# A change to a kernel

A Trainium2 kernel in Tile. Each change is traced through the code before it is run; then its result is given, and at the end why.

## The inputs

From the reference program:

~~~python
D_MODEL = 1024
BATCH = 1
SEQ = 128
DEPTH = 2
DEC_BATCH = 1
DEC_SEQ = 512
PAST_LEN = 256
GRID_W = 64
D_FF = 2816
N_MOD = 9
NORM_EPS = 1e-6
CHUNK = 128
D_SSM = 256
SSM_HEADS = 4
SSM_HEAD_DIM = 64
SSM_STATE = 128
SSM_GROUPS = 2
SSM_CONV = 3
SSM_CONV_CH = D_SSM + 2 * SSM_GROUPS * SSM_STATE
SSM_IN = D_SSM + SSM_CONV_CH + 2 * SSM_HEADS
D_HY = 256
HY_ORDER = 2
HY_CONV = 3
HY_BANDS = 16
HY_EMB = 1 + 2 * HY_BANDS
HY_HIDDEN = 64
HY_FAST_DECAY = 0.3
HY_SLOW_DECAY = 1.5
HY_TARGET = 1e-2
HY_IN = (HY_ORDER + 1) * D_HY
HY_FILT = 2 * HY_ORDER * D_HY
D_RET = 256
RET_HEADS = 4
RET_HEAD_DIM = 64
RET_IN = 4 * D_RET
ATT_HEADS = 4
ATT_KV_HEADS = 2
HEAD_DIM = 64
D_ATT = ATT_HEADS * HEAD_DIM
ATT_IN = D_ATT + 2 * ATT_KV_HEADS * HEAD_DIM
WINDOW = 128
ATT_BLOCK = 128
ROPE_BASE = 10000.0
D_MIX = D_SSM + D_HY + D_RET + D_ATT
D_IN = SSM_IN + HY_IN + RET_IN + ATT_IN
kernel_name = 'hybrid_ssd_hyena_retention_swa_prefix_trunk'
~~~

The reference program's inputs, by name, type and shape:

~~~text
x_prompt: float32 [1, 128, 1024]
x_sample: float32 [1, 512, 1024]
cache_k: float32 [1, 2, 256, 2, 64]
cache_v: float32 [1, 2, 256, 2, 64]
state_ssd: float32 [1, 2, 2, 4, 128, 64]
state_ret: float32 [1, 2, 2, 4, 64, 64]
c: float32 [1, 1024]
c_ctx: float32 [1024]
w_mod: float32 [2, 1024, 9216]
b_mod: float32 [2, 9216]
norm_w: float32 [2, 3, 1024]
ffn_w_in: float32 [2, 2, 1024, 5632]
ffn_w_out: float32 [2, 2, 2816, 1024]
mix_w_in: float32 [2, 1024, 3336]
mix_w_out: float32 [2, 1024, 1024]
ssd_conv_w: float32 [2, 3, 768]
ssd_conv_b: float32 [2, 768]
ssd_dt_bias: float32 [2, 2, 4]
ssd_a_log: float32 [2, 2, 4]
ssd_d: float32 [2, 4]
ssd_norm_w: float32 [2, 256]
hy_conv_w: float32 [2, 3, 768]
hy_conv_b: float32 [2, 768]
hy_w1: float32 [2, 33, 64]
hy_b1: float32 [2, 64]
hy_w2: float32 [2, 64, 64]
hy_b2: float32 [2, 64]
hy_w3: float32 [2, 64, 1024]
hy_freq: float32 [2, 64]
hy_bias: float32 [2, 2, 256]
ret_decay_logit: float32 [2, 2, 4]
ret_gn_w: float32 [2, 256]
attn_q_norm: float32 [2, 64]
attn_k_norm: float32 [2, 64]
attn_sink: float32 [2, 4]
~~~

## The kernel

This version passes the check below. Parts that the changes do not touch are left out, as marked.

~~~python
import math
from contextlib import ExitStack, contextmanager
import numpy as np
import concourse.bass as bass
import concourse.tile as tile
from concourse import mybir
from concourse.masks import make_identity
F32 = mybir.dt.float32
F32R = mybir.dt.float32r
AF = mybir.ActivationFunctionType
ALU = mybir.AluOpType
AX = mybir.AxisListType
PSUM = bass.MemoryType.PSUM
ADD, SUB, MUL, MAX, MIN, POW = ALU.add, ALU.subtract, ALU.mult, ALU.max, ALU.min, ALU.pow
NL = 2
# ... lines 16 to 22 stand in the diff
class PCols:
    def __init__(self):
        self.n = 0
        for name, w in (
            ("norm_w", 24), ("b_mod", 72), ("ssd_cw", 18), ("ssd_cb", 6), ("hy_cw", 18), ("hy_cb", 6),
            ("ssd_nw", 2), ("gn_w", 2), ("dt_bias", 1), ("hy_b1", 1), ("hy_b2", 1), ("hy_fr", 1),
            ("a_log", 8), ("d_skip", 4), ("sink", 4), ("dlog", 8), ("dlog2", 4),
        ):
            setattr(self, name, slice(self.n, self.n + w))
# ... lines 32 to 36 left out
class Trunk:
    def __init__(self, ctx, tc, I, O, tap=None):
        self.ctx, self.tc, self.nc, self.I, self.O = ctx, tc, tc.nc, I, O
        self.tap = tap or (lambda name, ap: None)
    def tt(self, out, a, b, op):
        self.nc.vector.tensor_tensor(out, a, b, op=op)
    def ts(self, out, a, s1, op0, s2=None, op1=None):
        if s2 is None:
            self.nc.vector.tensor_scalar(out, a, s1, None, op0=op0)
        else:
            self.nc.vector.tensor_scalar(out, a, s1, s2, op0=op0, op1=op1)
    def stt(self, out, a, s, b, op0, op1):
        self.nc.vector.scalar_tensor_tensor(out, a, s, b, op0=op0, op1=op1)
    def act(self, out, in_, f, **k):
# ... lines 51 to 71 stand in the diff
        n = int(np.prod(shape))
        t = t[:, :n]
        if len(shape) == 2:
            t = t.rearrange("p (a b) -> p a b", a=shape[0])
        elif len(shape) == 3:
            t = t.rearrange("p (a b c) -> p a b c", a=shape[0], b=shape[1])
        elif len(shape) == 4:
            t = t.rearrange("p (a b c d) -> p a b c d", a=shape[0], b=shape[1], c=shape[2])
        return t
    def small(self, shape, tag, bufs=2, dt=F32):
        return self.sp.tile(shape, dt, tag=tag, name=tag, bufs=bufs)
    def rsqrt(self, out, in_, scale):
        n = in_.shape[0]
        w = int(np.prod(in_.shape[1:]))
        v = self.small([128, 8], "rsq", bufs=4)
        self.ts(v[:n, :w], in_, scale, MUL, EPS, ADD)
        self.nc.gpsimd.tensor_tensor(out, v[:n, :w], self.mhalf[:n, :w], op=POW)
    def setup(self):
        tc, nc, ctx, I = self.tc, self.nc, self.ctx, self.I
        pool = lambda name, bufs=1, **k: ctx.enter_context(tc.tile_pool(name=name, bufs=bufs, **k))
        self.cp = cp = pool("const")
        self.sp = pool("small", 2)
# ... lines 94 to 100 stand in the diff
        self.ones = cp.tile([128, 128], F32, name="ones")
        nc.gpsimd.memset(self.ones, 1.0)
        self.mhalf = cp.tile([128, 8], F32, name="mhalf")
        nc.gpsimd.memset(self.mhalf, -0.5)
        self.sel = cp.tile([128, 2], F32, name="sel")
        self.dma(self.sel, I["sel"])
        cond = cp.tile([128, 8, 2], F32, name="cond")
        self.dma(cond, I["cond"])
        self.cs = cp.tile([128, 8, 32], F32, name="cs")
        nc.gpsimd.memset(self.cs, 0.0)
        self.act(self.cs[:, :, 0:2], cond, AF.Silu)
        self.par = []
        for li in range(NL):
            t = cp.tile([128, PC.n], F32, name=f"par{li}")
# ... lines 115 to 122 stand in the diff
    def ring(self, name, n=640, dt=F32):
        return self.ringp.tile([128, n], dt, tag="ring", name=name)
    def xnew(self):
        t = [self.ring(f"x{m}") for m in range(8)]
        self.x = [[t[m][:, 320 * g : 320 * g + 320] for g in range(2)] for m in range(8)]
    def xload(self, src, behind=False):
        for g in range(2):
            for m in range(8):
                i = self.nc.sync.dma_start(out=self.x[m][g], in_=src[m, :, g * 320 : (g + 1) * 320])
                if behind:
                    self.tc.keep_in_program_order(i)
    def xspill(self, li, g):
        if g == 0:
# ... lines 136 to 143 stand in the diff
        self.dma(self.amask, I["amask"])
        self.rope = cp.tile([128, 2, 4, 64], F32, name="rope")
        self.dma(self.rope, I["rope"])
        self.lag = cp.tile([128, 2, 128], F32, name="lag")
        self.dma(self.lag, I["lag"])
        self.ramp = cp.tile([128, 4], F32, name="ramp")
        self.dma(self.ramp, I["ramp"])
    @contextmanager
    def tmp(self):
        with self.tc.tile_pool(name="tmp", bufs=2, side="right", reuse_waits="tile") as self.tp:
            yield
    def modulation_start(self, li, idx, pool, blocks=range(4)):
        pm = self.par[li]
        for cb in blocks:
            cb += 4 * idx
            ps = self.mx(256)
            for kh in range(2):
                raw = pool.tile([128, 1024], F32, tag="wms", name="wms", bufs=WMS)
                self.dma(raw, self.I["wmod"][cb, kh])
                for kt in range(4):
                    self.mm(ps[32 * kt : 32 * kt + 32, :], self.cs[:, kh * 4 + kt, :],
                            raw[:, kt * 256 : (kt + 1) * 256], start=kh == 0, stop=kh == 1)
            row = pool.tile([128, 256], F32, tag="modrow", name="modrow", bufs=2)
            self.acopy(row, ps)
            p2 = self.mx(2, 2)
            for i in range(2):
                self.mm(p2[:, i, :], row[:, i * 128 : (i + 1) * 128], self.sel)
            b = pm[:, PC.b_mod][:, 2 * cb : 2 * cb + 2]
            self.tt(self.mod[li][:, 2 * cb : 2 * cb + 2, :], p2, b.unsqueeze(2).to_broadcast([128, 2, 2]), ADD)
            self.mod_finish(li, idx, 2 * cb - 8 * idx, 2)
    def mod_finish(self, li, idx, first, count):
        pm = self.par[li]
        m = self.mod[li][:, 8 * idx + first : 8 * idx + first + count, :]
        n, what = divmod(idx, 3)
        if what == 1:
            nw = pm[:, PC.norm_w][:, 8 * n + first : 8 * n + first + count].unsqueeze(2).to_broadcast([128, count, 2])
            self.stt(self.sc[li][:, n, first : first + count], m, 1.0, nw, ADD, MUL)
        elif what == 2:
            self.ts(self.gate[li][:, n, first : first + count], m, 1.0 if n == 1 else 0.5, MUL)
    def condb_start(self, pool):
        cb = pool.tile([128, 2, 1024], F32, name="condb", bufs=1)
        for j in range(4):
            row = self.ring("condrow")[:1, :512]
            self.dma(row, self.I["condr"][j : j + 1])
            ps = self.mx(512)
            self.mm(ps, self.ones[0:1, :], row)
            self.act(cb[:, j // 2, 512 * (j % 2) : 512 * (j % 2) + 512], ps, AF.Silu)
        return cb
    def modulation(self, todo, pool, tiles=range(8), bufs=2, pin=False, cb=None):
        nc = self.nc
        if cb is None:
            cb = pool.tile([128, 2, 1024], F32, name="condb", bufs=1)
            self.dma(cb, self.I["condb"])
            self.act(cb, cb, AF.Silu)
        for li, idx in todo:
            for mt in tiles:
                mt += 8 * idx
                raw = pool.tile([128, 1024], F32, tag="wm", name="wm", bufs=bufs)
                self.dma(raw, self.I["wmodT"][li, mt])
                for st in range(2):
                    junk = pool.tile([128, 1024], mybir.dt.bfloat16, tag="wmj", name="wmj", bufs=1)
                    i = self.modpiece(junk, raw, cb[:, st], self.mod[li][:, mt, st : st + 1])
                    if pin:
                        self.tc.keep_in_program_order(i)
                        if st == 0:
                            yield
                self.tt(self.mod[li][:, mt], self.mod[li][:, mt],
# ... lines 211 to 215 left out
                yield
    def modpiece(self, junk, raw, cb, out):
        return self.nc.vector.tensor_tensor_reduce(junk, raw, cb, 1.0, 0.0, op0=MUL, op1=ADD, accum_out=out)
    def norm_stats(self, g, adder, pin):
        s = self.tp.tile([128, 320], F32, tag="nsum", name="nsum", bufs=2)
        for m in range(8):
            if m == 0:
                self.act(s, self.x[m][g], AF.Square)
            else:
                sq = self.tp.tile([128, 320], F32, tag="nt", name="nsq", bufs=2)
                self.act(sq, self.x[m][g], AF.Square)
                adder.tensor_tensor(s, s, sq, op=ADD)
        ps = self.mx(8)
        for j in range(5):
            i = self.mm(ps[:64, j : j + 1], s[:, 64 * j : 64 * j + 64], self.ones[:, 0:1])
            if pin:
# ... lines 232 to 266 stand in the diff
            self.mm(ps, wh, h, start=k == 0, stop=False)
# ... lines 268 to 351 stand in the diff
        self.ts(a, ps, b, ADD, fr, MUL)
        magic = 12582912.0
        self.ts(k, a, 1.0 / (2.0 * math.pi), MUL, magic, ADD)
        self.ts(k, k, magic, SUB)
        for c in TWO_PI:
            self.stt(a, k, -c, a, MUL, ADD)
        self.ts(a, a, 3.1415925, MIN, -3.1415925, MAX)
        self.act(a, a, AF.Sin)
    def load_tables(self, pool, names=("fe", "fo", "ie")):
        I = self.I
# ... lines 362 to 369 left out
    def filters(self, layers):
        nc, I = self.nc, self.I
        out = {}
        with self.tc.tile_pool(name="filt", bufs=1, reuse_waits="tile") as p:
# ... lines 374 to 384 left out
            for li in layers:
# ... lines 386 to 390 left out
                for L, f0 in ((512, 128), (128, 0)):
                    ps = self.mx(L)
                    self.mm(ps[:64], W1[li], feats[:, f0 : f0 + L])
# ... lines 394 to 396 left out
                    self.mm(ps[:64], W2[li], h1[:64])
# ... lines 398 to 401 left out
                    nt = L // 128
                    for o in range(2):
                        w3 = p.tile([65, 512], F32, tag="w3", name="w3", bufs=1)
                        self.dma(w3, I["hy_w3"][li, o])
                        S = [p.tile([128, 4, 256], F32, tag=f"pm{j}", name=f"pm{j}")[:, :nt] for j in range(2)]
                        for t in range(nt):
                            if L == 512:
                                e, i = divmod(t, 2)
# ... lines 410 to 413 left out
                            self.mm(ps.rearrange("p a b -> p (a b)"), tok, w3)
                            hw = p.tile([128, 2, 256], F32, tag="hw", name="hw", bufs=1)
                            wt = win[:, t if L == 512 else 4]
                            self.tt(hw, ps, wt.unsqueeze(1).to_broadcast([128, 2, 256]), MUL)
                            if t == 0:
                                nc.vector.memset(hw[0:1, 1], 0.0)
                            self.tt(S[0][:, t], hw[:, 0], hw[:, 1], ADD)
                            self.tt(S[1][:, t], hw[:, 0], hw[:, 1], SUB)
                        if L == 512:
                            for c in range(2):
                                for kt in range(2):
                                    kout = p.tile([128, 2, 256], F32, tag="kout", name="kout")
                                    ps = self.mx(2, 256)
                                    for eo, tb in ((0, tab["fe"]), (1, tab["fo"])):
                                        for i in range(2):
                                            self.mm(ps[:, eo], tb[:, c, i, kt * 128 : (kt + 1) * 128], S[c][:, eo * 2 + i],
                                                    start=i == 0, stop=i == 1)
                                    ev = p.tile([128, 256], F32, tag="kev", name="kev", bufs=1)
                                    self.act(ev, ps[:, 0], AF.Copy, scale=1.0 / 512)
                                    self.stt(kout[:, 0], ps[:, 1], 1.0 / 512, ev, MUL, ADD)
                                    if c == 0:
                                        self.stt(kout[:, 1], ps[:, 1], -1.0 / 512, ev, MUL, ADD)
                                    else:
                                        self.stt(kout[:, 1], ps[:, 1], 1.0 / 512, ev, MUL, SUB)
                                    for hc in range(2):
                                        self.dma(ks[o, hc, :, c, :, kt], kout[:, :, hc * 128 : hc * 128 + 128])
                        else:
                            ps = self.mx(2, 256)
                            for c in range(2):
                                self.mm(ps[:, c], tab["c"][:, c], S[c][:, 0])
                            kco = p.tile([128, 2, 256], F32, tag="kout", name="kco")
# ... lines 445 to 461 stand in the diff
        w = self.wload(self.I["mixin"][li, i], 1024)
# ... lines 463 to 471 stand in the diff
        if ncw < CACT[silu]:
            self.act(o, pad[:, 1:642], AF.Identity, scale=W(1), bias=pm[:, cb][:, ncw : ncw + 1])
        else:
            self.ts(o, pad[:, 1:642], W(1), MUL, pm[:, cb][:, ncw : ncw + 1], ADD)
        self.stt(o, pad[:, 0:641], W(0), o, MUL, ADD)
        self.stt(o, pad[:, 2:643], W(2), o, MUL, ADD)
        if silu:
            self.act(o, o, AF.Silu)
        return u
    def hyena(self, li, U, ks, kc):
        nc = self.nc
        Y = U[2]
        with self.tc.tile_pool(name="hy", bufs=1, side=SIDES["hy"], reuse_waits="tile") as p:
            tab = self.load_tables(p)
            for o in range(2):
# ... lines 487 to 490 left out
                self.acopy(vt, pt.rearrange("p a b -> p (a b)"))
# ... lines 492 to 494 left out
                for c in range(2):
                    self.mm(pf[:, c], tab["c"][:, c], vt)
                y = p.tile([128, 2, 256], F32, tag="A", name="cy")
                t = p.tile([128, 2, 256], F32, tag="B", name="ct")
                self.tt(t, pf, kk, MUL)
                self.tt(y[:, 0], t[:, 0], t[:, 1], SUB)
# ... lines 501 to 504 left out
                for h in range(2):
                    for c in range(2):
                        self.mm(pi[:, h], y[:, c, h * 128 : h * 128 + 128], tab["c"][:, 2 + c], start=c == 0, stop=c == 1)
# ... lines 508 to 510 left out
            for o in range(2):
                for h in range(2):
                    src = U[o][h][:, 129:641].rearrange("p (s two) -> p two s", two=2)
                    pt = self.mx(4, 128)
                    for e in range(2):
                        for i in range(2):
                            self.tr(pt[:, 2 * e + i], src[:, e, 128 * i : 128 * i + 128])
                    vt = p.tile([128, 4, 128], F32, tag="vt", name="vt", bufs=2)
                    self.acopy(vt, pt)
# ... lines 520 to 522 left out
                    for c in range(2):
                        pf = self.mx(2, 2, 128)
                        for eo, tb in ((0, tab["fe"]), (1, tab["fo"])):
                            for kt in range(2):
                                for i in range(2):
                                    self.mm(pf[:, eo, kt], tb[:, c, i, kt * 128 : (kt + 1) * 128], vt[:, 2 * eo + i],
# ... lines 529 to 538 left out
                    a = p.tile([128, 2, 2, 128], F32, tag="A", name="A", bufs=1)
                    b = p.tile([128, 2, 2, 128], F32, tag="B", name="B", bufs=1)
# ... lines 541 to 573 left out
    def ssd(self, li, UZ, UX, UB, UC, dtw):
        nc, I, O, pm = self.nc, self.I, self.O, self.par[li]
        Y = UZ
        with self.tc.tile_pool(name="ssd", bufs=1, side=SIDES["ssd"], reuse_waits="tile") as p:
# ... lines 578 to 584 left out
            raw = sm([128, 40], "raw")
# ... lines 586 to 653 left out
            def out1(c):
# ... lines 655 to 658 left out
                EE = []
# ... lines 660 to 672 left out
                M = EE[0]
# ... lines 674 to 715 left out
            st = {}
# ... lines 717 to 722 left out
    def retention(self, li, UQ, UK, UV, UG):
        nc, I, O, pm = self.nc, self.I, self.O, self.par[li]
        Y = UG
        with self.tc.tile_pool(name="ret", bufs=1, side=SIDES["ret"], reuse_waits="tile") as p:
# ... lines 727 to 779 left out
            def out1(c):
                o = 128 * c
                M = sm([128, 2, 2, 128], "M", 2)
# ... lines 783 to 828 left out
            st = {}
# ... lines 830 to 835 left out
    def attention(self, li, UQ, UK, UV):
        nc, I, O, pm = self.nc, self.I, self.O, self.par[li]
        Y = UQ
        with self.tc.tile_pool(name="att", bufs=1, side=SIDES["att"], reuse_waits="tile") as p:
# ... lines 840 to 888 left out
            def scores(c):
# ... lines 890 to 894 left out
                lo, hi = 128 * blocks[0][0], 128 * blocks[-1][0] + 128
                h1 = min(hi, 512)
                mx = self.small([128, 4], "amx")
                sums = self.small([128, 4], "asum", 3)
                mx2 = self.small([128, 4], "amx2")
                sc = [sm([128, 640], "sc", SCB) for h in range(4)]
                for h in range(4):
# ... lines 902 to 915 left out
                    if hi > 512:
                        right = self.mx(128)
# ... lines 918 to 920 left out
                if hi > 512:
                    self.tt(mx, mx, mx2, MAX)
                self.tt(mx, mx, pm[:, PC.sink], MAX)
                neg = self.small([128, 4], "aneg")
                self.ts(neg, mx, -1.0, MUL)
                es = self.small([128, 4], "aes")
                self.tt(es, pm[:, PC.sink], neg, ADD)
                for h in range(4):
                    self.act(sc[h][:, lo:hi], sc[h][:, lo:hi], AF.Exp, bias=neg[:, h : h + 1], accum_out=sums[:, h : h + 1])
                self.act(es, es, AF.Exp)
                self.tt(sums, sums, es, ADD)
                nc.vector.reciprocal(sums, sums)
                return sc, sums, blocks
            def values(c, sc, sums, blocks):
# ... lines 935 to 938 left out
                for h in range(4):
                    kv = h // 2
                    pT = sm([128, 5, 128], "pT", 2)
                    p1 = self.mx(n1, 128)
                    for i in range(n1):
                        b = blocks[i][0]
                        self.tr(p1[:, i], sc[h][:, 128 * b : 128 * b + 128])
                    if h % 2:
                        self.acopy(pT[:, 0:n1], p1)
                    else:
                        nc.vector.tensor_copy(pT[:, 0:n1], p1)
                    if nb > 4:
                        p2 = self.mx(128)
                        b = blocks[4][0]
                        self.tr(p2, sc[h][:, 128 * b : 128 * b + 128])
                        self.acopy(pT[:, 4], p2)
                    for i, (_, src) in enumerate(blocks):
                        v = UV[:, 128 * src : 128 * src + 128] if src >= 0 else cv[:, -1 - src]
                        self.mm(po[:, h], pT[:, i], v[:, 64 * kv : 64 * kv + 64], start=i == 0, stop=i == nb - 1)
                ov = sm([128, 4, 64], "o", 2)
                self.tt(ov, po, sums.unsqueeze(2).to_broadcast([128, 4, 64]), MUL)
# ... lines 960 to 963 left out
                for h in range(2):
                    self.acopy(Y[h][:, o : o + 128], pt[:, h])
# ... lines 966 to 970 left out
            prev = None
            for c in range(5):
                st = scores(c)
                if prev is not None:
                    values(c - 1, *prev)
                prev = st
# ... lines 977 to 982 stand in the diff
        hy = [[self.conv_unit(li, 2 * j + h, PC.hy_cw, PC.hy_cb, 2 * j + h, False) for h in range(2)] for j in range(3)]
        if FPOS[li] == 3:
            kern.update(self.filters([li]))
        YH = self.hyena(li, hy, *kern[li])
        Y = list(YH)
        for name in ORDER:
            if name == "ssd":
                UZ = [self.mix_unit(li, 6 + h, AF.Silu) for h in range(2)]
# ... lines 991 to 1000 stand in the diff
                ur = [self.mix_unit(li, 14 + j, AF.Silu if j >= 6 else AF.Identity) for j in range(8)]
                y = self.retention(li, ur[0:2], ur[2:4], ur[4:6], ur[6:8])
            else:
                ua = [self.mix_unit(li, 22 + j) for j in range(4)]
                y = self.attention(li, ua[0:2], ua[2], ua[3])
# ... lines 1006 to 1011 stand in the diff
                for a, b, st in GCOLS[g]:
                    o = 320 * g + a + (off if st else 0)
                    src = Y[k][:, o : o + b - a]
                    self.acopy(self.hh[k][g][:, a:b], src)
                    self.tt(self.hl[k][g][:, a:b], src, self.hh[k][g][:, a:b].bitcast(F32), SUB)
        self.xnew()
        self.xload(self.xd, XB)
        for part, ks in enumerate(MPARTS[:-1]):
            for k in ks:
                split(k)
            nk = len(ks)
            per = max(1, 8 // nk)
            for b in range(8 // per):
                hi, lo = self.wload(I[f"mixout{part}"][li, b], per * nk * 128)
                for m in range(per):
                    for g in range(2):
                        ps = self.mmp.tile([128, 512], F32, tag="mm", name="mm")[:, :320]
                        self.mm3(ps, [(hi[:, j * 128 : (j + 1) * 128], lo[:, j * 128 : (j + 1) * 128],
                                       self.hh[k][g], self.hl[k][g]) for j, k in enumerate(ks, m * nk)])
                        self.accumulate(li, 1, per * b + m, g, ps)
        for k in MPARTS[-1]:
            split(k)
        with self.tmp():
            ws = [self.wload(I[f"mixout{len(MPARTS) - 1}"][li, b], 1024) for b in range(2)]
            for g in range(2):
                for m in range(8):
                    if g and m == NPOS:
                        next(done, None)
                    ps = self.mmp.tile([128, 512], F32, tag="mm", name="mm")[:, :320]
                    parts = []
                    for k in range(2):
                        b, j = divmod(m * 2 + k, 8)
                        parts.append((ws[b][0][:, j * 128 : (j + 1) * 128], ws[b][1][:, j * 128 : (j + 1) * 128],
                                      self.hh[6 + k][g], self.hl[6 + k][g]))
                    self.mm3(ps, parts)
                    self.accumulate(li, 1, m, g, ps)
                if g:
                    next(done, None)
                done = after_group(g)
                next(done, None)
            next(done, None)
# ... lines 1053 to 1055 left out
    def run(self):
        self.setup()
        with self.tc.tile_pool(name="start", bufs=2, side="right", reuse_waits="tile") as p, self.tmp():
# ... lines 1059 to 1061 left out
            norms = [self.norm(0, 0, g, nc.vector, True) for g in range(2)]
            scale = self.modulation([(0, 1)], p, tiles=range(4, 8), bufs=SMB, cb=cb)
            shift = self.modulation([(0, 0)], p, tiles=range(2 * SPE, 8), bufs=SMB, cb=cb)
            for j in range(2 + SPE):
                self.modulation_start(0, 1 if j < 2 else 0, p, range(j % 2, j % 2 + 1) if j < 4 else range(j - 2, j - 1))
                for gen in (scale, scale) if j < 2 else (shift,):
                    next(gen, None)
                for g in range(2):
                    if j == SORD[g] or j == SORD[2 + g]:
# ... lines 1071 to 1103 stand in the diff
            self.mix(li, kern, n2)
            for m in range(8):
                for g in range(2):
                    self.tap(f"x2_{li}_{m}_{g}", self.x[m][g])
            if li + 1 < NL:
# ... lines 1109 to 1114 stand in the diff
MPARTS = (0, 1, 2, 3, 4, 5), (6, 7)
FPOS = (0, 0)
# ... lines 1117 to 1124 stand in the diff
RATES = 1.5, 1.0, 1.0, 1.0
# ... lines 1126 to 1139 stand in the diff
    c = np.ascontiguousarray
    r = {}
    x = np.concatenate([a["x_prompt"][0], a["x_sample"][0]], axis=0)
    r["xT"] = c(x.T.reshape(8, 128, 640))
    cond = np.stack([a["c_ctx"], a["c"][0]], axis=0)
# ... lines 1145 to 1151 left out
    r["ffnin"] = c(w.transpose(0, 1, 5, 4, 3, 2, 6).reshape(NL, 2, 44, 128, 1024))
    w = a["ffn_w_out"].reshape(NL, 2, 22, 128, 8, 128).transpose(0, 1, 4, 3, 2, 5)
    r["ffnoutA"] = c(w[:, :, :, :, :KMAIN].reshape(NL, 2, 8, 128, KMAIN * 128))
    w = w[:, :, :, :, KMAIN:].transpose(0, 1, 2, 4, 3, 5).reshape(NL, 2, 3, 8, 128, 128)
    r["ffnoutB"] = c(w.transpose(0, 1, 2, 4, 3, 5).reshape(NL, 2, 3, 128, 1024))
# ... lines 1157 to 1164 left out
    first = {"ssd": 0, "ret": 512, "att": 768}
    rows = np.concatenate([np.arange(256, 512)] + [np.arange(first[n], first[n] + 256) for n in ORDER])
    w = a["mix_w_out"][:, rows, :].reshape(NL, 8, 128, 8, 128)
    for part, ks in enumerate(MPARTS):
# ... lines 1169 to 1213 left out
    up = (i[:, None] <= i[None, :]).astype(f)
    r["tri"] = c(np.stack([up, up.T], axis=1))
    left = np.where(i[None, :] >= i[:, None], 0, NEG).astype(f)
    right = np.where(i[None, :] <= i[:, None], 0, NEG).astype(f)
# ... lines 1218 to 1252 left out
    ws = wins[1].reshape(256, 2, 256).transpose(1, 0, 2).reshape(4, 128, 256)
# ... lines 1254 to 1259 left out
def build(tc, I, O, tap=None):
    with ExitStack() as ctx:
        Trunk(ctx, tc, I, O, tap).run()
def kernel(**inputs):
# ... lines 1264 to 1267 left out
    I = {k: nc.dram_tensor(f"in_{k}", v.shape, mybir.dt.from_np(v.dtype), kind="ExternalInput").ap()
# ... lines 1269 to 1278 left out
~~~

## The check

Each version is built for the chip and then run in the instruction-level simulator with its race detector on. The run must end, and the outputs must be finite and agree with the reference within bounds. A version can fail by a data race, a semaphore race, a deadlock, NaN or inf, wrong values, a read of memory that it has not written, or a refusal by the build. The simulator fills memory that was never written with NaN and refuses most reads of bytes that still belong to an earlier tile. Tile gives a tile its slot at its first write; tiles of one tag take their slots in the order in which the code first writes them, while other ready work may be reordered; a deadlock over slots is found when the kernel is built. The race detector takes semaphore waits and drains, with what follows from them, as order. Queue order serves between TensorE's matmuls and transposes, except in the row-tile case below; on another engine it does not order a compute instruction's write after an earlier compute instruction's read, whatever the distance. It also counts as data races, when nothing orders them, two engines on one PSUM bank and 32-partition quadrant, reads included; two matmuls from different row tiles of one tiling mode into one bank and quadrant; and two Pool instructions in which different Q7 cores both read or both write the same 16 partitions, the cores being counted from each operand's start partition. A wait on an engine's compute instruction covers its earlier compute instructions. Most reads of SBUF or PSUM bytes last written under another tensor's name are refused, padding included.

## Change 1, to the kernel above

~~~diff
--- before.py
+++ after.py
@@ -16,7 +16,7 @@
 EPS = 1e-6
 NEG = -1.0e30
 GCOLS = ((0, 128, 0), (128, 320, 1)), ((0, 320, 1),)
-FFN_CHUNKS = (6, 5, 4, 4, 3)
+FFN_CHUNKS = (4, 4, 4, 4, 3, 3)
 KMAIN = 19
 def coff(c):
     return 0 if c == 0 else 129 + 128 * (c - 1)
@@ -51,21 +51,20 @@
         self.nc.scalar.activation(out, in_, f, **k)
     def acopy(self, out, in_):
         self.nc.scalar.copy(out, in_)
-    def ccopy(self, out, in_):
-        if CGACT:
-            self.acopy(out, in_)
-        else:
-            self.nc.vector.tensor_copy(out, in_)
     def dma(self, out, in_):
         self.nc.sync.dma_start(out=out, in_=in_)
-    def mm(self, out, lhsT, rhs, start=True, stop=True):
-        return self.nc.tensor.matmul(out, lhsT=lhsT, rhs=rhs, start=start, stop=stop)
+    def mm(self, out, lhsT, rhs, start=True, stop=True, **k):
+        return self.nc.tensor.matmul(out, lhsT=lhsT, rhs=rhs, start=start, stop=stop, **k)
     def tr(self, out, in_):
         n = in_.shape[0]
         b = in_.base_partition()
         self.nc.tensor.transpose(out, in_, self.ident[b : b + n, b : b + n])
     def mx(self, *shape):
-        t = self.mxp.tile([128, 512], F32, tag="mx", name="mx")
+        self.turn = (self.turn + 1) % 5
+        if self.wide and self.turn >= 3:
+            t = self.xtp.tile([128, 512], F32, tag="xt", name="mx")
+        else:
+            t = self.mxp.tile([128, 512], F32, tag="mx", name="mx")
         return self.shaped(t, shape)
     @staticmethod
     def shaped(t, shape):
@@ -94,7 +93,9 @@
         self.wp = pool("w", 3)
         self.ringp = pool("ring", NB)
         self.mmp = pool("mmp", 3, space=PSUM)
-        self.mxp = pool("mxp", 5, space=PSUM)
+        self.xtp = pool("xtp", 2, space=PSUM)
+        self.mxp = pool("mxp", 3, space=PSUM)
+        self.turn, self.wide = 0, False
         self.drp = pool("dr", 1, space=bass.MemoryType.DRAM)
         self.ident = cp.tile([128, 128], F32, name="ident")
         make_identity(nc, self.ident)
@@ -115,8 +116,11 @@
             self.dma(t, I["par"][li])
             self.par.append(t)
         self.xnew()
-        self.hw = [[cp.tile([128, 8, 322 if g == 0 else 320], F32R, name=f"h{p}{g}") for g in range(2)] for p in "hl"]
-        self.hh, self.hl = ([[self.hw[p][g][:, m, 0:320] for g in range(2)] for m in range(8)] for p in range(2))
+        self.H0 = [cp.tile([128, 4, 2, 320], F32R, name=f"h0{p}") for p in "hl"]
+        self.HX = [cp.tile([128, 4, 320], F32R, name=f"hx{p}") for p in "hl"]
+        self.H3 = [cp.tile([128, 4, 320], F32R, name=f"h3{p}") for p in "hl"]
+        self.hh, self.hl = ([[self.H0[p][:, m % 4, m // 4], (self.HX, self.H3)[m // 4][p][:, m % 4]] for m in range(8)]
+                            for p in range(2))
         self.mod = [cp.tile([128, 72, 2], F32, name=f"mod{li}") for li in range(NL)]
         self.sc = [cp.tile([128, 3, 8, 2], F32, name=f"sc{li}") for li in range(NL)]
         self.gate = [cp.tile([128, 3, 8, 2], F32, name=f"gate{li}") for li in range(NL)]
@@ -136,8 +140,8 @@
             self.xd = self.drp.tile([8, 128, 640], F32, name=f"xd{li}")
         for m in range(8):
             self.dma(self.xd[m, :, g * 320 : (g + 1) * 320], self.x[m][g])
-    def setup_mix(self):
-        cp, nc, I = self.cp, self.nc, self.I
+    def setup_mix(self, cp):
+        I = self.I
         self.tri = cp.tile([128, 2, 128], F32, name="tri")
         self.dma(self.tri, I["tri"])
         self.amask = cp.tile([128, 640], F32, name="amask")
@@ -232,35 +236,68 @@
                 self.tc.keep_in_program_order(i)
         rs = self.small([64, 5], "nrs")
         self.rsqrt(rs, ps[:64, 0:5], 1.0 / 1024)
-        dg = self.tp.tile([64, 5, 64], F32, tag="ndg", name="ndg", bufs=1)
+        dg = self.tp.tile([128, 320], F32, tag="nt", name="ndg", bufs=2)[:64].rearrange("p (a b) -> p a b", a=5)
         self.tt(dg, self.ident[:64, :64].unsqueeze(1).to_broadcast([64, 5, 64]),
                 rs.unsqueeze(2).to_broadcast([64, 5, 64]), MUL)
         pb = self.mx(320)
         self.mm(pb, self.ones[:64, :], dg.rearrange("p a b -> p (a b)"))
         return pb
-    def shifts(self, li, n):
-        sh = self.mod[li][:, 24 * n : 24 * n + 8, :]
-        self.acopy(self.hw[0][0][:, :, 320:322], sh)
-        self.tt(self.hw[1][0][:, :, 320:322], sh, self.hw[0][0][:, :, 320:322].bitcast(F32), SUB)
+    def normed(self, li, n, g, j, pb):
+        t = self.ring("hb").rearrange("p (a b) -> p a b", a=2)
+        for i in range(2):
+            m = j + 4 * i
+            self.tt(t[:, i], self.x[m][g], pb, MUL)
+            for a, b, st in GCOLS[g]:
+                self.act(t[:, i, a:b], t[:, i, a:b], AF.Identity, scale=self.sc[li][:, n, m, st : st + 1],
+                         bias=self.mod[li][:, 24 * n + m, st : st + 1])
+        return t
+    def split(self, hi, lo, t):
+        self.acopy(hi, t)
+        self.tt(lo, t, hi.bitcast(F32), SUB)
     def norm(self, li, n, g, adder=None, pin=False):
         pb = self.norm_stats(g, adder or self.nc.gpsimd, pin)
         yield
-        for m in range(0, 8, 2):
-            t = self.tp.tile([128, 2, 320], F32, tag="nx", name="nx", bufs=NXB)
-            for i in range(2):
-                for a, b, st in GCOLS[g]:
-                    self.stt(t[:, i, a:b], self.x[m + i][g][:, a:b], self.sc[li][:, n, m + i, st : st + 1], pb[:, a:b], MUL, MUL)
-            hi = self.hw[0][g][:, m : m + 2, 0:320]
-            self.acopy(hi, t)
-            self.tt(self.hw[1][g][:, m : m + 2, 0:320], t, hi.bitcast(F32), SUB)
-    def wload(self, src, n):
+        kept = []
+        for j in range(4):
+            t = self.normed(li, n, g, j, pb)
+            if g == 0:
+                self.split(self.H0[0][:, j], self.H0[1][:, j], t)
+            else:
+                if n == 1:
+                    self.split(self.HX[0][:, j], self.HX[1][:, j], t[:, 0])
+                self.split(self.H3[0][:, j], self.H3[1][:, j], t[:, 1])
+                if n != 1:
+                    kept.append(t)
+                    if not pin:
+                        self.sums(j, t)
+        if pin and g:
+            yield
+            for j in range(4):
+                self.sums(j, kept[j])
+    def sums(self, j, t):
+        b = lambda p, i: self.H0[p][:, j, i].bitcast(F32)
+        q = self.ring("hq").rearrange("p (a b) -> p a b", a=2)
+        r = self.ring("hr").rearrange("p (a b) -> p a b", a=2)
+        self.tt(r[:, 0], t[:, 0], b(0, 0), SUB)
+        self.tt(r[:, 0], r[:, 0], b(1, 0), SUB)
+        self.tt(q[:, 0], t[:, 0], t[:, 1], SUB)
+        self.split(self.HX[0][:, j], self.HX[1][:, j], r[:, 0])
+        self.tt(q[:, 1], t[:, 1], r[:, 0], SUB)
+        self.split(self.T[0][:, j, 0:2], self.T[1][:, j, 0:2], q)
+        self.tt(r[:, 1], b(0, 1), q[:, 1], SUB)
+        self.tt(r[:, 1], r[:, 1], b(1, 1), ADD)
+        self.split(self.T[0][:, j, 2], self.T[1][:, j, 2], r[:, 1])
+    @contextmanager
+    def factors(self):
+        with self.tc.tile_pool(name="fac", bufs=1, side="left", reuse_waits="tile") as p:
+            self.T = [p.tile([128, 4, 3, 320], F32R, name=f"t{q}") for q in "hl"]
+            yield
+    def rawload(self, src, n):
         raw = self.wp.tile([128, 1024], F32, tag="raw", name="raw", bufs=RB)[:, :n]
         self.dma(raw, src)
-        hi = self.wp.tile([128, 1024], F32R, tag="hi", name="hi", bufs=WB)[:, :n]
-        lo = self.wp.tile([128, 1024], F32R, tag="lo", name="lo", bufs=WB)[:, :n]
-        self.acopy(hi, raw)
-        self.tt(lo, raw, hi.bitcast(F32), SUB)
-        return hi, lo
+        return raw
+    def wload(self, src, n):
+        return self.wsplit(self.rawload(src, n))
     def mm3(self, ps, parts):
         last = len(parts) - 1
         for k, (wh, wl, h, l) in enumerate(parts):
@@ -268,84 +305,146 @@
             self.mm(ps, wh, l, start=False, stop=False)
             self.mm(ps, wl, h, start=False, stop=k == last)
     def unit(self, w, g, M=128):
-        n = 322 if g == 0 else 320
-        ps = self.mmp.tile([128, 512], F32, tag="mm", name="mm")[:M, :n]
+        ps = self.mmp.tile([128, 512], F32, tag="mm", name="mm")[:M, :320]
         hi, lo = w
         self.mm3(ps, [(hi[:, k * M : (k + 1) * M], lo[:, k * M : (k + 1) * M],
-                       self.hw[0][g][:, k, :n], self.hw[1][g][:, k, :n]) for k in range(8)])
+                       self.hh[k][g], self.hl[k][g]) for k in range(8)])
         return ps
+    def wsplit(self, t):
+        n = int(np.prod(t.shape[1:]))
+        hi = self.wp.tile([128, 1024], F32R, tag="hi", name="hi", bufs=WB)[:, :n]
+        lo = self.wp.tile([128, 1024], F32R, tag="lo", name="lo", bufs=WB)[:, :n]
+        self.acopy(hi, t)
+        self.tt(lo, t, hi.bitcast(F32), SUB)
+        return hi, lo
+    def factor(self, which):
+        if which in ("B11", "B21"):
+            return [[self.H0[p][:, j, which == "B21"] for p in range(2)] for j in range(4)]
+        if which in ("B22", "T1"):
+            return [[(self.H3 if which == "B22" else self.HX)[p][:, j] for p in range(2)] for j in range(4)]
+        return [[self.T[p][:, j, ("T3", "T2", "T4").index(which)] for p in range(2)] for j in range(4)]
+    def product(self, ps, w, half, which, first, last):
+        for j, (h, l) in enumerate(self.factor(which)):
+            c = slice(512 * half + 128 * j, 512 * half + 128 * j + 128)
+            k = {} if first else {"skip_group_check": True}
+            self.mm(ps, w[0][:, c], h, start=first and j == 0, stop=False, **k)
+            self.mm(ps, w[0][:, c], l, start=False, stop=False, **k)
+            self.mm(ps, w[1][:, c], h, start=False, stop=j == 3, **k)
     def accumulate(self, li, n, m, g, ps):
         for a, b, st in GCOLS[g]:
             xs = self.x[m][g][:, a:b]
             self.stt(xs, ps[:, a:b], self.gate[li][:, n, m, st : st + 1], xs, MUL, ADD)
+    def quad(self, li, w, f, sp, mp, halves, ahead=None):
+        nc = self.nc
+        gate, up = ahead or (self.rawload(self.I["ffnin"][li, w, 2 * f + i], 1024) for i in range(2))
+        a11, a12, a21, a22 = gate[:, :512], gate[:, 512:], up[:, :512], up[:, 512:]
+        sa = sp.tile([128, 2, 512], F32, tag="sa", name="sa", bufs=1)
+        sb = sp.tile([128, 2, 512], F32, tag="sb", name="sb", bufs=SB)
+        add = lambda o, a, b, op: nc.gpsimd.tensor_tensor(o, a, b, op=op)
+        ab = self.wsplit(gate)
+        add(sa[:, 0], a21, a11, SUB)
+        add(sb[:, 0], a21, a22, ADD)
+        add(sa[:, 1], sb[:, 0], a11, SUB)
+        add(sb[:, 1], a12, sa[:, 1], SUB)
+        new = lambda pool, tag, name: pool.tile([128, 512], F32, tag=tag, name=name)[:, :320]
+        A, B, C = new(self.mmp, "mm", "mm"), new(self.xtp, "xt", "mb"), new(self.xtp, "xt", "mc")
+        sg = mp.tile([128, 640], F32, tag="sg", name="sg", bufs=2)
+        gu = mp.tile([128, 640], F32, tag="gu", name="gu", bufs=2)
+        def copied(ps, name):
+            t = mp.tile([128, 320], F32, tag="cp", name=name, bufs=3)
+            self.acopy(t, ps)
+            return t
+        self.product(B, ab, 1, "B21", True, True)
+        self.product(A, ab, 0, "B11", True, False)
+        p1 = copied(A, "p1")
+        self.tt(sg[:, :320], B, p1, ADD)
+        self.act(sg[:, :320], sg[:, :320], AF.Silu)
+        wa = self.wsplit(sa.rearrange("p a b -> p (a b)"))
+        self.product(C, wa, 0, "T3", True, False)
+        p7 = copied(C, "p7")
+        yield
+        w4 = self.wsplit(a22)
+        self.product(A, wa, 1, "T2", False, False)
+        q = copied(A, "q")
+        self.product(C, w4, 0, "T4", False, True)
+        self.tt(gu[:, :320], C, q, ADD)
+        self.tt(gu[:, :320], gu[:, :320], sg[:, :320], MUL)
+        gh = self.ring("gh", 640, F32R)
+        gl = self.ring("gl", 640, F32R)
+        if halves:
+            self.split(gh[:, :320], gl[:, :320], gu[:, :320])
+        yield
+        wb = self.wsplit(sb.rearrange("p a b -> p (a b)"))
+        self.product(A, wb, 0, "T1", False, False)
+        self.tt(gu[:, 320:], A, p7, ADD)
+        yield
+        self.product(A, wb, 1, "B22", False, True)
+        self.act(sg[:, 320:], A, AF.Silu)
+        self.tt(gu[:, 320:], gu[:, 320:], sg[:, 320:], MUL)
+        o = 320 if halves else 0
+        self.split(gh[:, o:], gl[:, o:], gu[:, o:])
+        self.G.append([(gh[:, 320 * g : 320 * g + 320], gl[:, 320 * g : 320 * g + 320]) for g in range(2)])
     def ffn(self, li, w, todo, rate, after_group, ahead=()):
         I, n = self.I, 2 * w
-        ff = 0
-        with self.tc.tile_pool(name="ffn", bufs=2, side="right", reuse_waits="tile") as mp, self.tmp(), \
-                self.tc.tile_pool(name="mods", bufs=1, side="right", reuse_waits="tile") as modp:
+        pool = lambda name: self.tc.tile_pool(name=name, bufs=2, side="right", reuse_waits="tile")
+        with pool("ws") as sp, pool("ffn") as mp, pool("mods") as modp, self.tmp():
             mods = self.modulation(todo, modp, bufs=MBUF, pin=PIN) if todo else iter(())
             credit = 0.0
-            for ci, nk in enumerate(FFN_CHUNKS):
-                G = []
-                for f in range(ff, ff + nk):
-                    wg, wu = (ahead[i] if 2 * f + i < len(ahead) else self.wload(I["ffnin"][li, w, 2 * f + i], 1024)
-                              for i in range(2))
-                    gh = self.ring("gh", 640, F32R)
-                    gl = self.ring("gl", 640, F32R)
+            self.G = []
+            def finish(q):
+                for _ in q:
+                    pass
+            def down(ff, nk):
+                G, self.G = self.G[:nk], self.G[nk:]
+                for m in range(8):
+                    hi, lo = self.wload(I["ffnoutA"][li, w, m, :, ff * 128 : (ff + nk) * 128], nk * 128)
                     for g in range(2):
-                        c = slice(320 * g, 320 * g + 320)
-                        pg = self.unit(wg, g)
-                        if g == 0:
-                            cg = mp.tile([128, 2, 2], F32, tag="cg", name="cg", bufs=3)
-                            self.ccopy(cg[:, 0], pg[:, 320:322])
-                        t = mp.tile([128, 320], F32, tag="sg", name="sg", bufs=3)
-                        for a, b, st in GCOLS[g]:
-                            self.act(t[:, a:b], pg[:, a:b], AF.Silu, bias=cg[:, 0, st : st + 1])
-                        pu = self.unit(wu, g)
-                        if g == 0:
-                            self.ccopy(cg[:, 1], pu[:, 320:322])
-                        p = mp.tile([128, 320], F32, tag="gu", name="gu")
-                        for a, b, st in GCOLS[g]:
-                            self.stt(p[:, a:b], pu[:, a:b], cg[:, 1, st : st + 1], t[:, a:b], ADD, MUL)
-                        self.acopy(gh[:, c], p)
-                        self.tt(gl[:, c], p, gh[:, c].bitcast(F32), SUB)
-                        credit += 2.0 if ci == 0 else rate
-                        while credit >= 1.0:
-                            next(mods, None)
-                            credit -= 1.0
-                    G.append([(gh[:, 320 * g : 320 * g + 320], gl[:, 320 * g : 320 * g + 320]) for g in range(2)])
-                if ci == len(FFN_CHUNKS) - 1:
-                    for _ in mods:
-                        pass
-                if ci < len(FFN_CHUNKS) - 1:
-                    for m in range(8):
-                        hi, lo = self.wload(I["ffnoutA"][li, w, m, :, ff * 128 : (ff + nk) * 128], nk * 128)
-                        for g in range(2):
-                            ps = self.mmp.tile([128, 512], F32, tag="mm", name="mm")[:, :320]
-                            self.mm3(ps, [(hi[:, k * 128 : (k + 1) * 128], lo[:, k * 128 : (k + 1) * 128]) + G[k][g]
-                                          for k in range(nk)])
-                            self.accumulate(li, n, m, g, ps)
-                        next(mods, None)
-                else:
-                    ws = [self.wload(I["ffnoutB"][li, w, b], 1024) for b in range(3)]
-                    for g in range(2):
-                        for m in range(8):
-                            if g and m == NPOS:
-                                next(done, None)
-                            ps = self.mmp.tile([128, 512], F32, tag="mm", name="mm")[:, :320]
-                            parts = []
-                            for k in range(nk):
-                                b, j = divmod(m * nk + k, 8)
-                                parts.append((ws[b][0][:, j * 128 : (j + 1) * 128],
-                                              ws[b][1][:, j * 128 : (j + 1) * 128]) + G[k][g])
-                            self.mm3(ps, parts)
-                            self.accumulate(li, n, m, g, ps)
-                        if g:
-                            next(done, None)
-                        done = after_group(g)
+                        ps = self.mmp.tile([128, 512], F32, tag="mm", name="mm")[:, :320]
+                        self.mm3(ps, [(hi[:, k * 128 : (k + 1) * 128], lo[:, k * 128 : (k + 1) * 128]) + G[k][g]
+                                      for k in range(nk)])
+                        self.accumulate(li, n, m, g, ps)
+                    next(mods, None)
+            ends = [sum(FFN_CHUNKS[: i + 1]) for i in range(len(FFN_CHUNKS))]
+            prev = None
+            for f in range(22):
+                q = self.quad(li, w, f, sp, mp, f == 21, ahead if f == 0 else None)
+                next(q)
+                if prev is not None:
+                    next(prev)
+                next(q)
+                if prev is not None:
+                    finish(prev)
+                    if f in ends:
+                        ci = ends.index(f)
+                        down(f - FFN_CHUNKS[ci], FFN_CHUNKS[ci])
+                prev = q
+                credit += 4.0 if f < FFN_CHUNKS[0] else 2.0 * rate
+                while credit >= 1.0:
+                    next(mods, None)
+                    credit -= 1.0
+            finish(prev)
+            for _ in mods:
+                pass
+            nk = FFN_CHUNKS[-1]
+            ws = [self.wload(I["ffnoutB"][li, w, b], 1024) for b in range(3)]
+            G = self.G
+            for g in range(2):
+                for m in range(8):
+                    if g and m == NPOS:
                         next(done, None)
+                    ps = self.mmp.tile([128, 512], F32, tag="mm", name="mm")[:, :320]
+                    parts = []
+                    for k in range(nk):
+                        b, j = divmod(m * nk + k, 8)
+                        parts.append((ws[b][0][:, j * 128 : (j + 1) * 128],
+                                      ws[b][1][:, j * 128 : (j + 1) * 128]) + G[k][g])
+                    self.mm3(ps, parts)
+                    self.accumulate(li, n, m, g, ps)
+                if g:
                     next(done, None)
-                ff += nk
+                done = after_group(g)
+                next(done, None)
+            next(done, None)
     def sin(self, pool, a, ps, b, fr):
         n, L = a.shape
         k = pool.tile([64, 512], F32, tag="sk", name="sk")[:, :L]
@@ -445,17 +544,14 @@
                             self.act(kco, ps, AF.Copy, scale=1.0 / 128)
                             self.dma(kc[o], kco)
         return out
-    def evacuate(self, ps, g, out, cg, func=AF.Identity):
-        if g == 0:
-            self.ccopy(cg, ps[:, 320:322])
-        for a, b, st in GCOLS[g]:
-            self.act(out(320 * g + a, 320 * g + b), ps[:, a:b], func, bias=cg[:, st : st + 1])
+    def evacuate(self, ps, g, out, func=AF.Identity, apart=False):
+        for a, b in ((0, 128), (128, 320)) if apart and g == 0 else ((0, 320),):
+            self.act(out(320 * g + a, 320 * g + b), ps[:, a:b], func)
     def mix_unit(self, li, i, func=AF.Identity):
         w = self.wload(self.I["mixin"][li, i], 1024)
         u = self.ring(f"u{i}", 644)
-        cg = self.small([128, 2], "ucg", 4)
         for g in range(2):
-            self.evacuate(self.unit(w, g), g, lambda a, b: u[:, a:b], cg, func)
+            self.evacuate(self.unit(w, g), g, lambda a, b: u[:, a:b], func)
         return u
     def conv_unit(self, li, i, cw, cb, ncw, silu):
         pm = self.par[li]
@@ -463,9 +559,8 @@
         pad = self.ring("pad", 644)
         for z in (0, 129, 642):
             self.nc.gpsimd.memset(pad[:, z : z + 1], 0.0)
-        cg = self.small([128, 2], "ucg", 4)
         for g in range(2):
-            self.evacuate(self.unit(w, g), g, lambda a, b: pad[:, a + 1 + (a >= 128) : b + 1 + (a >= 128)], cg)
+            self.evacuate(self.unit(w, g), g, lambda a, b: pad[:, a + 1 + (a >= 128) : b + 1 + (a >= 128)], apart=True)
         W = lambda k: pm[:, cw][:, 3 * ncw + k : 3 * ncw + k + 1]
         u = self.ring(f"u{i}", 644)
         o = u[:, 0:641]
@@ -977,6 +1072,17 @@
             values(4, *prev)
         return Y
     def mix(self, li, kern, after_group):
+        with self.tc.tile_pool(name="mixc", bufs=1, side="left", reuse_waits="tile") as p:
+            self.setup_mix(p)
+            self.wide = True
+            Y = self.mixers(li, kern)
+            self.wide = False
+        with ExitStack() as ctx:
+            self.fac = ctx
+            ctx.enter_context(self.factors())
+            self.mix_out(li, Y, after_group)
+            self.fac = ctx.pop_all()
+    def mixers(self, li, kern):
         I = self.I
         if FPOS[li] == 2:
             kern.update(self.filters([li]))
@@ -991,10 +1097,9 @@
                 sc = [self.conv_unit(li, 8 + j, PC.ssd_cw, PC.ssd_cb, j, True) for j in range(6)]
                 w = self.wload(I["mixdt"][li], 64)
                 dtw = []
-                cg = self.small([128, 2], "ucg", 4)[:8]
                 for g in range(2):
                     d = self.ring("dtw")[:8]
-                    self.evacuate(self.unit(w, g, M=8), g, lambda a, b: d[:, a - 320 * g : b - 320 * g], cg)
+                    self.evacuate(self.unit(w, g, M=8), g, lambda a, b: d[:, a - 320 * g : b - 320 * g])
                     dtw.append(d[:, :320])
                 y = self.ssd(li, UZ, sc[0:2], sc[2:4], sc[4:6], dtw)
             elif name == "ret":
@@ -1006,6 +1111,9 @@
             for h in range(2):
                 self.tap(f"y{name}_{li}_{h}", y[h][:, 0:640])
             Y += y
+        return Y
+    def mix_out(self, li, Y, after_group):
+        I = self.I
         def split(k):
             off = 1 if k < 2 else 0
             for g in range(2):
@@ -1071,33 +1179,29 @@
                         next(norms[g], None)
             for _ in shift:
                 pass
-            self.shifts(0, 0)
-            ahead = [self.wload(self.I["ffnin"][0, 0, i], 1024) for i in range(2)]
+            ahead = [self.rawload(self.I["ffnin"][0, 0, i], 1024) for i in range(2)]
             for n in norms:
                 next(n, None)
+        self.fac = ExitStack()
+        self.fac.enter_context(self.factors())
+        next(norms[1], None)
         kern = self.filters([0]) if FPOS[0] == 0 else {}
-        self.setup_mix()
         todo = [[(0, i) for i in range(2, TSPLIT[0])], [(0, i) for i in range(TSPLIT[0], 9)] + [(1, i) for i in range(TSPLIT[1])],
                 [(1, i) for i in range(TSPLIT[1], TSPLIT[2])], [(1, i) for i in range(TSPLIT[2], 9)]]
         for li in range(NL):
             def n1(g):
-                if g == 0:
-                    self.shifts(li, 1)
                 yield from self.norm(li, 1, g)
                 self.xspill(li, g)
             def n2(g):
-                if g == 0:
-                    self.shifts(li, 2)
                 yield from self.norm(li, 2, g)
             def n3(g):
                 if li + 1 < NL:
-                    if g == 0:
-                        self.shifts(li + 1, 0)
                     yield from self.norm(li + 1, 0, g)
                 else:
                     self.store(g)
                     yield
             self.ffn(li, 0, todo[2 * li], RATES[2 * li], n1, () if li else ahead)
+            self.fac.close()
             for m in range(8):
                 for g in range(2):
                     self.tap(f"x1_{li}_{m}_{g}", self.x[m][g])
@@ -1109,6 +1213,7 @@
                 if FPOS[1] == 0:
                     kern.update(self.filters([li + 1]))
             self.ffn(li, 1, todo[2 * li + 1], RATES[2 * li + 1], n3)
+        self.fac.close()
 ORDER = ("ssd", "att", "ret")
 SIDES = {"hy": "left", "ssd": "right", "ret": "left", "att": "right"}
 XB = False
@@ -1117,8 +1222,6 @@
 ALAG = 2
 RLAG = 1
 SLAG = 1
-NXB = 2
-CGACT = True
 MBUF = 2
 NPOS = 8
 TSPLIT = 8, 3, 8
@@ -1126,14 +1229,15 @@
 PIN = True
 WB = 3
 EACT = 1
-RB = 2
-WMS = 6
-SMB = 4
+RB = 3
+SB = 2
+WMS = 5
+SMB = 3
 SPE = 4
 CACT = 0, 0
 SORD = 0, 0, 2, 9
 SCB = 8
-NB = 22
+NB = 18
 def prepare(inp):
     a = {k: np.asarray(v) for k, v in inp.items()}
     f = np.float32
~~~

### Trace

1. The hunks in order.
- `FFN_CHUNKS` becomes (4, 4, 4, 4, 3, 3), sum 22. `ccopy` goes and `mm` takes extra keywords. `mx` alternates between tags "mx" and "xt" while `self.wide`.
- PSUM pools become mmp 3, xtp 2, mxp 3. `hw` is replaced by `H0`, `HX`, `H3`. `setup_mix` takes a pool.
- `shifts` goes. `normed` adds the shift as an activation bias. `sums` writes `HX` and `T`. `wload` is divided into `rawload` and `wsplit`.
- `unit` loses its two shift columns. `factor`, `product` and `quad` are new, and `ffn` interleaves two quads. The `evacuate` calls lose `cg`.
- `mix` is divided into `mixers` and `mix_out` under the pools "mixc" and "fac". In `run`, the `shifts` calls go and `ahead` holds raw tiles.
- Constants: RB 3, SB 2, WMS 5, SMB 3, NB 18. `SORD = 0, 0, 2, 9` and `SPE = 4` stay.

2. PSUM total. 3 + 2 + 3 = 8 banks, and the Trainium skill gives eight banks of 2 KiB per partition. A [128, 512] F32 tile is one bank. This closes.

3. Is the algebra of `quad` right? `sa[0]` = a21−a11, `sb[0]` = a21+a22 = S1, `sa[1]` = S1−a11 = S2, `sb[1]` = a12−S2 = S4. In `sums`, t[0] = b12 and t[1] = b22. Then r0 = b12−b11 = T1, q0 = b12−b22, q1 = b22−T1 = T2, r1 = b21−T2.
- B + p1 = a12·b21 + a11·b11 = C11, the gate of group 0.
- A then holds P1 + S2·T2 = U2. C holds P7 + a22·(b21−T2). C + q = C21, the up value of group 0.
- A += S1·T1, and with p7 this gives C22. A += S4·b22 gives C12, and Silu is taken of that.
All four are right. Column `512 * half + 128 * j` is k = 4·half + j, as in `unit`.

4. Do the flags hold across the PSUM reads? Only the first matmul into A, B or C has `start`, since `start=first and j == 0`. The later products carry `start=False`. The Trainium skill says that such a matmul adds where the written bit is set, and that a synchronised read of a partial sum between matmuls is allowed. Tile orders the `copied` read against the next product. This closes.

5. Slots in `quad`, at f = 1 with quad 0 as `prev`. First writes of "hi": ab0, wa0, w4_0, ab1, wa1, wb0, w4_1. When w4_1 is written, wa1 and wb0 are live and ab1 is finished, so three slots suffice. "cp" at p7_1: p7_0 is live, while q_0 and p1_0 are done; three suffice. `sb`, `sg` and `gu` hold two quads each. "xt" holds B and C; C_0 ends in section 2 of quad 0, before quad 1 begins. A_0, A_1 and one tile of another use fit mmp's three. No cycle appears.

6. Ring with NB 18. Before `down` at f = 4, the x tiles take 8 and quads 0 to 3 take 8, which makes 16. `gh` of quad 4 is first written at its finish, after `down`. In the last chunk 8 + 6 tiles stand with `hb`, `hq` and `hr`, which makes 17. In `mix_out`, 8 for Y and 8 for x make 16. These close.

7. mxp with 3 at the start. Both `pb` tiles are held from j = 0, leaving one bank for `modulation_start`. Its `ps` is released by `self.acopy(row, ps)` before `p2` is first written. One bank is enough.

8. `self.T` at the start. `norm(0, 0, 1, …, True)` yields before `sums`. `next(norms[1], None)` follows `self.fac.enter_context(self.factors())`, so `T` exists by then. This closes for T.

9. Moved read: the shift. Formerly `self.shifts(0, 0)` ran after `for _ in shift`, and `norm` read only `sc`. Now `normed` reads `bias=self.mod[li][:, 24 * n + m, st : st + 1]`. Are all eight shift columns of `mod[0]` written when the first norm resumes?
- Scale: j = 0 and j = 1 call `modulation_start(0, 1, …)` on blocks 0 and 1, columns 8 to 11. `scale` is advanced twice in each and covers tiles 4 to 7. `sc` is complete after j = 1.
- Shift: j = 2, 3, 4 and 5 call `modulation_start(0, 0, …)` on blocks 0, 1, 2 and 3. Block cb writes columns 2·cb and 2·cb + 1. The `shift` generator has `range(2 * SPE, 8)` = range(8, 8), which is empty.
- Norm: `if j == SORD[g] or j == SORD[2 + g]` gives both groups j = 0, where they stop at the first yield. Group 0 resumes at j = 2, after that trip's `modulation_start`.
So at j = 2 only columns 0 and 1 of `mod[0]` have been written.

10. The resumed generator runs to its end in that one `next`, since `pin and g` is false for g = 0. Its first `normed` has j = 0: i = 0 reads column 0, which is written, and i = 1 has m = 4 and reads `mod[0][:, 4, 0:1]` and then `[:, 4, 1:2]`. Column 4 is written by block 2, two trips later at j = 4. The later columns 2 to 7 are read too, all before their writers in the code.

11. Could something else have filled those bytes? `self.mod` is a bare `cp.tile([128, 72, 2], F32, …)` with no memset in the printed setup. The printed writers are the `tt` of `modulation_start` and `modulation`'s `modpiece` with the `tt` after it. Lines 1059 to 1061 are left out; they must give `nc` and `cb` that the next lines use, and nothing printed suggests that they write shift columns. Could reordering save it? The later write comes after the read in the code, so Tile records a write-after-read, which makes the write wait. The read of column 4 is therefore early on every schedule.

12. What follows. The bias bytes belong to no earlier tile and hold the simulator's NaN fill. The Trainium skill gives an ACTIVATE as func(scale·in + bias), so if the read were let through `t[:, 1]` would become NaN, and `split` would carry it into `H0` and every FFN product. Group 1 resumes only after the loop, when all columns are written, so its own bias read is good; `sums` still takes in `H0`.

13. Later calls. n1, n2 and n3 read shifts computed by `todo` lists in earlier FFN passes, and `for _ in mods` drains them before `after_group`. Those reads close. In `mix` the new `HX` contents for n = 1 are b12, by `if n == 1`, so `hh` is right for the mixers.

14. Weighing. The algebra, flags, banks and slots close. The read of shift columns by group 0's first norm, at j = 2 against writes at j = 3, 4 and 5, is certain on any schedule and is met before the first FFN matmul. The forecast is a read of never-written memory, whose NaN fill would otherwise spread to every output.

Verdict before the run: it reads memory that it has not written, or goes out of bounds (chance of passing: 6 in 100).

### Result

The version read memory that it had not written, or went out of bounds.

~~~text
RuntimeError: Attempt to read data for sbuf tensor mod0_112 (id: 28) accessed memory that's uninitialized
~~~

## Trying a fix

Steps 9 to 11 already found this fault. The name `mod0` in the message is `self.mod[0]`, read as bias by `normed` when group 0 resumes at j = 2. `SORD[2]` must become 5, the trip whose `modulation_start` writes block 3, columns 6 and 7.

~~~diff
--- before.py
+++ after.py
@@ -1236,5 +1236,5 @@
 SPE = 4
 CACT = 0, 0
-SORD = 0, 0, 2, 9
+SORD = 0, 0, 5, 9
 SCB = 8
 NB = 18
~~~

At j = 5 all four shift blocks stand before the resume in the code, so every bias read of group 0 follows its writer. Group 0's `pb` is held for three more trips; with group 1's that leaves one of three mxp banks, which `modulation_start` already lives with at j = 1. Ring use does not grow. The main risk is a second fault in the untested quads, flags or pools. Chance of passing: 80 in 100.

The patched version passed the check.

The run confirms the order fix; it was not made on a chip. The patch cures the fault: group 0 resumes after all four shift blocks. In code order the rest of that norm now follows the blocks of j = 3 to 5, as its reads of their columns require. "`SORD[2]` must become 5" is too strong: a value that j never reaches, as the fourth entry 9 already is, leaves the resume to the closing `next(n, None)`.

## Why change 1 failed

The rule is the check's: bytes never written may as a rule not be read as an activation's bias. The old kernel had the same `SORD`, but its `norm` read only scales, and `self.shifts(0, 0)` took the shifts after `for _ in shift`. On a chip (not run) the failing code still places the read before the write, so leftover bytes would serve as the shift: harm.

The trace in hindsight. The forecast was right. Steps 9 and 10 decided it. Step 9's closing "only columns 0 and 1 of `mod[0]`" holds for the shift columns alone, since the scale columns from 8 up were written at j = 0 and j = 1.

Two asides are false. Step 12 says the NaN goes into "every FFN product"; the factors T3 (b12 − b22) and B22 come from group 1 alone, so two of the seven products have clean operands. Step 13 says n1, n2 and n3 read shifts from "earlier FFN passes"; n1 and n3 read shifts finished in the same `ffn` call (idx 3 for n1 at li = 0, from `todo[0]`), drained before `after_group`.

Step 9's "complete" `sc` rests partly on left-out lines of `modulation`. The pass of the patched version bears out what the trace found on slots, flags and algebra.

To carry over. When a change moves a read from after a loop into a generator that is resumed inside it, list which columns have been written at the trip that resumes it; schedule constants such as `SORD` may have been safe only for the old reads.
